# A change to a kernel

A Trainium2 kernel in raw Bass. Each change is traced through the code before it is run; then its result is given, and at the end why.

## The inputs

From the reference program:

~~~python
D_MODEL = 1024
BATCH = 1
SEQ = 256
DEPTH = 2
N_MIXERS = 2
N_META = 16
RMS_EPS = 1e-6
RET_HEADS = 4
RET_QK_DIM = D_MODEL // RET_HEADS
RET_V_DIM = 2 * D_MODEL // RET_HEADS
RET_CHUNK = 128
ROPE_BASE = 10000.0
LRU_WIDTH = D_MODEL
LRU_BLOCKS = 4
LRU_BLOCK_W = LRU_WIDTH // LRU_BLOCKS
LRU_C = 8.0
LRU_CONV_W = 4
LRU_CONV_LEFT = 2
FFN_HIDDEN = 3 * D_MODEL
FFN_CONV_W = 3
FFN_CONV_LEFT = 1
N_RET = (DEPTH + 1) // 2
N_LRU = DEPTH // 2
kernel_name = "hybrid_retention_rglru_convffn_encoder"
_drawn_inputs = setup_inputs
def setup_inputs(seed: int = 0) -> dict:
    key = jax.random.key(seed)
    ks = jax.random.split(key, 20)
    D, R, F, NB, bw = D_MODEL, LRU_WIDTH, FFN_HIDDEN, LRU_BLOCKS, LRU_BLOCK_W
    nrm = jax.random.normal
    a0 = jax.random.uniform(ks[12], (N_LRU, 2, R), jnp.float32, 0.9, 0.999)
    p = a0 ** (1.0 / LRU_C)
    lam = jnp.log(p) - jnp.log1p(-p)
    return {
        "x": nrm(ks[0], (BATCH, SEQ, D), jnp.float32),
        "meta_tokens": nrm(ks[1], (N_META, D), jnp.float32),
        "norm_gains": 1.0 + 0.05 * nrm(ks[2], (DEPTH, 4, D), jnp.float32),
        "ret_w_in": nrm(ks[3], (N_RET, D, 6 * D), jnp.float32) * D ** -0.5,
        "ret_w_out": nrm(ks[4], (N_RET, 2 * D, D), jnp.float32) * (2 * D) ** -0.5,
        "lru_w_in": nrm(ks[5], (N_LRU, D, 2 * R), jnp.float32) * D ** -0.5,
        "lru_conv_w": nrm(ks[6], (N_LRU, LRU_CONV_W, R), jnp.float32) * LRU_CONV_W ** -0.5,
        "lru_conv_b": 0.01 * nrm(ks[7], (N_LRU, R), jnp.float32),
        "lru_w_a": nrm(ks[8], (N_LRU, 2, NB, bw, bw), jnp.float32) * bw ** -0.5,
        "lru_b_a": 0.01 * nrm(ks[9], (N_LRU, 2, R), jnp.float32),
        "lru_w_i": nrm(ks[10], (N_LRU, 2, NB, bw, bw), jnp.float32) * bw ** -0.5,
        "lru_b_i": 0.01 * nrm(ks[11], (N_LRU, 2, R), jnp.float32),
        "lru_lambda": lam,
        "lru_w_out": nrm(ks[13], (N_LRU, R, D), jnp.float32) * R ** -0.5,
        "ffn_w_in": nrm(ks[14], (DEPTH, D, 2 * F), jnp.float32) * D ** -0.5,
        "ffn_conv_w": nrm(ks[15], (DEPTH, FFN_CONV_W, 2 * F), jnp.float32) * FFN_CONV_W ** -0.5,
        "ffn_conv_b": 0.01 * nrm(ks[16], (DEPTH, 2 * F), jnp.float32),
        "ffn_w_out": nrm(ks[17], (DEPTH, F, D), jnp.float32) * F ** -0.5,
    }
def setup_inputs(seed=0):
    import zlib
    import numpy as np
    out = dict(_drawn_inputs(seed))
    spreads = {}
    factors = {'lru_b_a': 45.412, 'lru_b_i': 27.139, 'ffn_conv_b': 3.056}
    for name, (base, spread) in spreads.items():
        noise = np.random.default_rng([zlib.crc32(name.encode()), seed]).standard_normal(out[name].shape)
        drawn = base * np.exp(spread * noise) if base else spread * noise
        out[name] = __import__('jax').numpy.asarray(drawn.astype(out[name].dtype))
    for name, factor in factors.items():
        out[name] = (out[name] * factor).astype(out[name].dtype)
    return out
~~~

## The kernel

This version passes the check below. Parts that the changes do not touch are left out, as marked.

~~~python
from contextlib import ExitStack
import concourse.bass as bass
from concourse import mybir
import numpy as np
F32 = mybir.dt.float32
F16 = mybir.dt.float16
ALU = mybir.AluOpType
ACTF = mybir.ActivationFunctionType
AX_X = mybir.AxisListType.X
P = 128
BANK = 512
EPS = 1e-6
W_SCALE = 2.0 ** 6
A_SCALE = 2.0 ** 4
UNSCALE = 1.0 / (W_SCALE * A_SCALE)
D = 1024
SEQ = 256
META = 16
T = SEQ + META
DT = D // P
HEADS = 4
# ... lines 22 to 27 stand in the diff
DECAY_W = 2 * P + T
KC = 8
CW = 512
SUB = 4
RET_IN = [3 * h for h in range(HEADS)]
RET_OUT = 3 * HEADS
FFN_CHUNKS = 2 * FFN // CW
# ... lines 35 to 45 stand in the diff
ESTIMATE = {which: n + 1 for n, which in enumerate(_order)}
MEAN = {which: n + 1 for n, which in enumerate(w for w in _order if w[0] != "head")}
Y_FFN = [HEADS, HEADS + FFN_CHUNKS + 4]
Y_LRU = HEADS + FFN_CHUNKS
PAR_ROWS = [8 * DT, 88, 4 * FT, 4 * FT, 4 * FT, 4 * FT]
PAR_COL = [0, 0, 88, 88 + 4 * FT, 88 + 8 * FT, 88 + 12 * FT]
# ... lines 52 to 55 left out
def build(nc, x, meta, gains, ret_w_in, ret_w_out, lru_w_in, lru_conv_w, lru_conv_b, lru_w_a, lru_b_a,
# ... lines 57 to 59 left out
    with ctx:
        def sb(name, shape, dt=F32):
            return ctx.enter_context(nc.sbuf_tensor(name, shape, dt))
        def sem(name):
            return ctx.enter_context(nc.semaphore(name))
        stage = [sb(f"stage{s}", [P, KC, CW]) for s in range(2)]
        w_hi = [sb(f"w_hi{s}", [P, KC, CW], F16) for s in range(2)]
        w_lo = [sb(f"w_lo{s}", [P, KC, CW], F16) for s in range(2)]
# ... lines 68 to 71 left out
        a_lo = sb("a_lo", [P, DT, T], F16)
        y_hi = sb("y_hi", [P, FT, T], F16)
        y_lo = sb("y_lo", [P, FT, T], F16)
# ... lines 75 to 81 stand in the diff
        eps_sb = sb("eps_sb", [P, 1])
        est_warm = sb("est_warm", [P, 1])
        rs0 = sb("rs0", [P, T])
# ... lines 85 to 92 left out
        spc = sb("spc", [P, 2, 16])
        work = sb("work", [P, 10 * 4 * T])
        work16 = sb("work16", [P, 14 * T + 6 * BANK], F16)
        off = 0
        def carve(*shape):
            nonlocal off
            n = int(np.prod(shape))
            v = work[:, off:off + n]
            off += n
            if len(shape) == 2:
                v = v.rearrange("p (a b) -> p a b", b=shape[1])
            if len(shape) == 3:
                v = v.rearrange("p (a b c) -> p a b c", b=shape[1], c=shape[2])
            return v
# ... lines 107 to 118 left out
        s_hi = work16[:, 8 * T + 6 * BANK:11 * T + 6 * BANK].rearrange("p (a b) -> p a b", b=T)
        s_lo = work16[:, 11 * T + 6 * BANK:14 * T + 6 * BANK].rearrange("p (a b) -> p a b", b=T)
        off = 0
# ... lines 122 to 146 stand in the diff
        PARAMS = Y + 3
        H_ROW = [X + 2, X + 3, Y + 2, Y + 3]
        GN = X + 3
        def gain(norm, dt):
            return gains_sb[:, norm * DT + dt:norm * DT + dt + 1]
        LC, LB, LBA, LBI, LL = 0, 32, 40, 56, 72
        def lpar(base, i):
            return par[:, base + i:base + i + 1]
# ... lines 155 to 162 left out
        for layer in range(2):
# ... lines 164 to 170 left out
        table_landed = sem("table_landed")
        w_landed = [[sem(f"w_landed{s}_{j}") for j in range(2)] for s in range(2)]
        whi_made = sem("whi_made")
        wlo_made = sem("wlo_made")
        w_used = sem("w_used")
# ... lines 176 to 181 left out
        par_ready = sem("par_ready")
# ... lines 183 to 225 left out
        fylo_made = sem("fylo_made")
        x_out = sem("x_out")
        x_mid = sem("x_mid")
# ... lines 229 to 236 stand in the diff
        gt_out = sem("gt_out")
        gt_gelu = sem("gt_gelu")
        both = sem("both")
# ... lines 240 to 248 left out
        dve_step = sem("dve_step")
        pool_step = sem("pool_step")
        def landed(c):
            gates = sum(g <= c and g % 2 == c % 2 for g in (GW0, GW1))
# ... lines 253 to 258 stand in the diff
            sp.dma_start(ident_sb[:], ident).then_inc(x_landed, 16)
            sp.dma_start(x_in[0:META, 0, :], meta).then_inc(x_landed, 16)
            sp.dma_start(x_in[META:P, 0, :], x[0, 0:P - META, :]).then_inc(x_landed, 16)
            sp.dma_start(x_in[:, 1, :], x[0, P - META:2 * P - META, :]).then_inc(x_landed, 16)
            sp.dma_start(x_in[0:META, 2, :], x[0, 2 * P - META:SEQ, :]).then_inc(x_landed, 16)
            sp.dma_start(*gain_load).then_inc(gain_landed, 16)
            def load(c, pieces, i=0):
                s = c % 2
                for half in range(2):
                    if c >= 2:
                        sp.wait_ge(wlo_made, SUB * (c - 2) + 2 * half + 2 + 2 * SUB * i)
# ... lines 270 to 277 left out
            def load_plain(c, w, k0, n0):
                load(c, lambda half: [(half_slot(c, half), rows(w, k0, half)[:, :, n0:n0 + CW])])
# ... lines 280 to 285 left out
            def load_gates(c, block0):
                def pieces(half):
                    n = block0 + half
                    to = half_slot(c, half).rearrange("p a b -> p (a b)").rearrange(
                        "p (d g k e) -> p d g k e", d=2, g=2, k=2)
                    return [(to[:, d, g, :, :], w[0, d, n].rearrange("(k p) e -> p k e", p=P))
                            for g, w in enumerate((lru_w_a, lru_w_i)) for d in range(2)]
                load(c, pieces)
            wi, wo = ret_w_in[0], ret_w_out[0]
            for h in range(HEADS):
                load_pair(RET_IN[h], wi, h * 2 * P, D + h * 2 * P)
                if h == 0:
                    sp.dma_start(ones_sb[:], ones).then_inc(const_landed, 16)
                    sp.dma_start(rope_sb[:], rope).then_inc(table_landed, 16)
                load_plain(RET_IN[h] + 1, wi, 0, 2 * D + h * HEAD_V)
# ... lines 301 to 325 stand in the diff
                sp.wait_ge(fin_out, b + 1)
                tt, half = b // 2, b % 2
                sp.dma_start(out[0, tt * P:(tt + 1) * P, half * BANK:(half + 1) * BANK],
                             fin[:, tt, half * BANK:(half + 1) * BANK]).then_inc(stored, 16)
            sp.wait_ge(stored, 64)
        @block.scalar
# ... lines 332 to 340 stand in the diff
                if n > 1:
                    act.wait_ge(rs_made, n - 1)
                act.activation(rs0[:, t0:T], ps[:, bank, t0:T], ACTF.Abs_reciprocal_sqrt,
                               bias=eps_sb[:, 0:1]).then_inc(rs_est, 1)
            def load_estimate_table():
                act.activation(est_warm[:], eps_sb[:], ACTF.Abs_reciprocal_sqrt)
            def norm_input(i, t0):
                for dt in range(DT):
                    if i == 0:
                        act.wait_ge(h_in, dt + 1)
                    else:
                        act.wait_ge(h_new, (i - 1) * DT + dt + 1)
                    act.activation(a_hi[:, dt, t0:T], hT[:, dt, t0:T], ACTF.Copy,
                                   scale=gain(2 * i, dt)).then_inc(ahi_made, 1)
                    act.activation(sq[:, dt, t0:T], hT[:, dt, t0:T], ACTF.Square).then_inc(h_sq, 1)
# ... lines 356 to 362 stand in the diff
            act.wait_ge(eps_set, 1)
            load_estimate_table()
# ... lines 365 to 443 left out
            def ffn_chunk(layer, first_in, i, b):
# ... lines 445 to 468 left out
                act.activation(dst, u_y[b][:, :, t0:T], ACTF.Copy).then_inc(yhi_made, 1)
                prep(c + 3, 1, i)
            def ffn_in(layer, first_in):
                prep(first_in + 2, 0)
                prep(first_in + 2, 1)
                for b in range(2):
                    ffn_chunk(layer, first_in, 0, b)
                with act.Fori(1, FFN_CHUNKS // 2) as i:
# ... lines 477 to 554 stand in the diff
            load_estimate_table()
            out_squares(LRU_OUT + 1, 2, 1, T0_LRU_OUT)
# ... lines 557 to 563 left out
            for n in range(2 * FFN_OUT_K):
# ... lines 565 to 568 left out
                            prep(c + 2, q)
                if n == 2 * FFN_OUT_K - 2:
# ... lines 571 to 577 stand in the diff
                            act.wait_ge(fin_sum, b)
                        act.activation(fin_sq, ps[:, (X, Y)[half] + tt, :], ACTF.Square, scale=UNSCALE,
                                       accum_out=fin_s[:, half, tt:tt + 1]).then_inc(fin_sum, 1)
            act.wait_ge(fin_ms, 1)
            act.activation(fin_s[:, 3, :], fin_s[:, 2, :], ACTF.Abs_reciprocal_sqrt, scale=1.0 / D,
                           bias=eps_sb[:, 0:1]).then_inc(fin_est, 1)
        @block.vector
        def _(dve):
            step = [0]
            def mark(ins):
                step[0] += 1
                ins.then_inc(dve_step, 1)
                return step[0]
            def after(n):
                dve.wait_ge(dve_step, n)
            def link(ins):
# ... lines 594 to 603 stand in the diff
                link(dve.tensor_tensor(rs1[:, t0:T], rs0[:, t0:T], rs0[:, t0:T], ALU.mult))
                link(dve.scalar_tensor_tensor(out=rs1[:, t0:T], in0=ps[:, bank, t0:T], scalar=EPS,
                                              in1=rs1[:, t0:T], op0=ALU.add, op1=ALU.mult))
                dve.scalar_tensor_tensor(out=to[:, t0:T], in0=rs1[:, t0:T], scalar=3.0, in1=rs0[:, t0:T],
                                         op0=ALU.subtract, op1=ALU.mult).then_inc(rs_made, 1)
# ... lines 609 to 611 left out
            def norm_low(i, dt, t0):
                dve.wait_ge(ahi_made, i * DT + dt + 1)
# ... lines 614 to 658 left out
            def times_rs(dst, first, t0=0):
                return dve.tensor_tensor(dst[:, :, t0:T], ps[:, first:first + 4, t0:T],
                                         rs_in[:, t0:T].unsqueeze(1).to_broadcast([P, 4, T - t0]), ALU.mult)
# ... lines 662 to 690 left out
            def lru_rates():
# ... lines 692 to 705 left out
                dve.tensor_scalar(spc[:, 1, :], z2, -8.0, None, ALU.mult).then_inc(par_ready, 1)
            cos = rope_sb[:, 0:1, :].to_broadcast([P, 2, T])
            sin = rope_sb[:, 1:2, :].to_broadcast([P, 2, T])
            for h in range(HEADS):
# ... lines 710 to 716 stand in the diff
                dve.tensor_tensor(rot[:, 0], rot[:, 0], rotp[:, 0], ALU.subtract)
                after(prods[3])
                dve.tensor_tensor(rot[:, 1], rot[:, 1], rotp[:, 1], ALU.add).then_inc(rot_done, 1)
                prep(c + 2, 0)
                dve.wait_ge(qkhi_made, h + 1)
# ... lines 722 to 728 stand in the diff
                    rsqrt(rs, GN, 0, ESTIMATE[("head", h - 1)])
                dve.wait_ge(s_up, h + 1)
                for n, (m0, m) in enumerate(TOK_TILES):
                    last = dve.tensor_tensor(sT[0:m, n, :], ps[0:m, X + n, 0:T],
                                             decay_sb[0:m, h, 2 * P - m0:2 * P - m0 + T], ALU.mult)
                last.then_inc(s_dec, 1)
                dve.wait_ge(shi_made, h + 1)
                dve.tensor_tensor(s_lo[:, 0:2, :], sT[:, 0:2, :], s_hi[:, 0:2, :], ALU.subtract)
                dve.tensor_tensor(s_lo[0:META, 2, :], sT[0:META, 2, :], s_hi[0:META, 2, :],
                                  ALU.subtract).then_inc(slo_made, 1)
# ... lines 739 to 742 left out
                for n, (_, m) in enumerate(TOK_TILES):
                    dve.wait_ge(vhi_made, NTT * h + n + 1)
                    last = dve.scalar_tensor_tensor(out=v_lo[0:m, n, :], in0=vs[0:m, n, :],
                                                    scalar=vsum[0:m, n, 1:2], in1=v_hi[0:m, n, :],
                                                    op0=ALU.add, op1=ALU.subtract)
                last.then_inc(vlo_made, 1)
                prep(c + 3, 0)
                if h:
                    head_y(h - 1)
                    head_low(h - 1)
# ... lines 753 to 759 stand in the diff
                for q in range(SUB):
                    prep(c + 4, q)
# ... lines 762 to 778 left out
                    rsqrt_input(1, 0)
            def ffn_chunk(layer, first_in, i, b):
# ... lines 781 to 787 stand in the diff
                dve.wait_ge(mid_tap, n0 + 1)
                order = (2, 3, 0, 1)
                for n in order:
                    dve.scalar_tensor_tensor(
                        out=u_cv[b][:, n, t0 + 1:T], in0=u_in[b][:, n, t0:T - 1],
                        scalar=cnow[b][:, cpar_col(0, n):cpar_col(0, n) + 1],
                        in1=u_cv[b][:, n, t0 + 1:T], op0=ALU.mult, op1=ALU.add).then_inc(left_tap, 1)
                for m, n in enumerate(order):
                    dve.wait_ge(left_tap, 4 * n0 + m + 1)
                    last = dve.scalar_tensor_tensor(
# ... lines 798 to 800 left out
                last.then_inc(conv_done, 1)
                prep(c + 2, 2, i)
                prep(c + 2, 3, i)
            def ffn_in(layer, first_in):
                for b in range(2):
                    ffn_chunk(layer, first_in, 0, b)
                with dve.Fori(1, FFN_CHUNKS // 2) as i:
# ... lines 808 to 818 stand in the diff
                prep(XR1, q)
# ... lines 820 to 828 stand in the diff
                done = {}
                for t in taps:
                    sh = t - LRU_LEFT
                    a, b = max(0, -sh), T - max(0, sh)
                    for n in range(4):
# ... lines 834 to 836 left out
                        last = dve.scalar_tensor_tensor(
# ... lines 838 to 841 left out
                last.then_inc(x_conv, 1)
                dve.wait_ge(xhi_made, k + 1)
                dve.tensor_tensor(xc_lo[k], xc[:, 4 * k:4 * k + 4, :], xc_hi[k],
# ... lines 845 to 871 stand in the diff
                gg = ggel[blk // 2][:, 2 * (blk % 2):2 * (blk % 2) + 2, :]
                dve.wait_ge(both, blk + 1)
                dve.wait_ge(gt_gelu, blk // 2 + 1)
                dve.tensor_tensor(xc[:, two, :], hf[:, two, :], gg, ALU.mult).then_inc(ly_raw, 1)
            def lru_y_low(blk):
                two = slice(2 * blk, 2 * blk + 2)
# ... lines 878 to 911 stand in the diff
            out_scale(2, 1, T0_LRU_OUT)
# ... lines 913 to 951 left out
        def _(pool):
            step = [0]
            def link(ins):
                step[0] += 1
                ins.then_inc(pool_step, 1)
                pool.wait_ge(pool_step, step[0])
            def sum_tiles(signal, n_tiles, t0, ready, n_ready):
                pool.wait_ge(ready, n_ready + 2)
                ins = pool.tensor_tensor(sq_sum[:, t0:T], sq[:, 0, t0:T], sq[:, 1, t0:T], ALU.add)
                for dt in range(2, n_tiles):
                    link(ins)
                    pool.wait_ge(ready, n_ready + dt + 1)
                    ins = pool.tensor_tensor(sq_sum[:, t0:T], sq_sum[:, t0:T], sq[:, dt, t0:T], ALU.add)
# ... lines 965 to 971 left out
            def ffn_chunk(layer, i, b):
# ... lines 973 to 983 left out
                two = bass.ds(4 * i + 2 * b, 2) if dynamic else slice(4 * i + 2 * b, 4 * i + 2 * b + 2)
# ... lines 985 to 996 left out
            pool.wait_ge(par_ready, 1)
            ffn_in(0)
# ... lines 999 to 1018 stand in the diff
        @block.tensor
        def _(pe):
            def three(o, w_h, w_l, x_h, x_l, start, stop):
                pe.matmul(o, w_h, x_h, start=start, stop=False)
                pe.matmul(o, w_h, x_l, start=False, stop=False)
                return pe.matmul(o, w_l, x_h, start=False, stop=stop)
            def chunk(c, banks, xh, xl, k0, t0, first=True, last=True, need=None, i=0, stat=None, bank3=None):
                s = c % 2
                for k in range(KC):
                    if k % 2 == 0:
                        pe.wait_ge(wlo_made, SUB * c + k // 2 + 1 + 2 * SUB * i)
                    if need:
                        need(k0 + k)
                    if stat and k == KC - 1:
                        stat()
                    for n in range(4):
                        if bank3 and k == 0 and n == 3:
                            bank3()
                        col = slice(n * P, (n + 1) * P)
                        mm = three(ps[:, banks + n, t0:T], w_hi[s][:, k, col], w_lo[s][:, k, col],
                                   xh[:, k0 + k, t0:T], xl[:, k0 + k, t0:T],
                                   first and k == 0, last and k == KC - 1)
                    if k % 2 == 1:
                        mm.then_inc(w_used, 1)
# ... lines 1043 to 1135 left out
            def ffn_in(layer, first_in, i_sub):
# ... lines 1137 to 1139 left out
                with pe.Fori(1, FFN_CHUNKS // 2) as i:
                    for b in range(2):
                        pe.wait_ge(u_out, layer * FFN_CHUNKS + b - 1 + 2 * i)
                        chunk(first_in + b, (X, Y)[b], a_hi, a_lo, 0, t0, i=i)
            def gated(layer):
                return lambda k: pe.wait_ge(fylo_made, layer * FFN_CHUNKS + k // 2 + 1)
            ffn_in(0, FFN0_IN, 1)
            for n in range(2 * FFN_OUT_K):
# ... lines 1148 to 1184 stand in the diff
            chunk(LRU_OUT + 1, Y, y_hi, y_lo, 0, T0_LRU_OUT)
            mean_output(2, T0_LRU_OUT)
            ffn_in(1, FFN1_IN, 3)
            pe.wait_ge(u_out, 2 * FFN_CHUNKS)
            for b in range(4):
                tt, half = b // 2, b % 2
                for n in range(4):
                    t0 = META + tt * P
                    mm = pe.transpose(ps[:, H_ROW[b], n * P:(n + 1) * P], hT[:, half * 4 + n, t0:t0 + P],
# ... lines 1194 to 1227 left out
    decay = np.exp(log_gamma[None, :, None] * away[:, None, :]) * d ** -0.5 / A_SCALE
# ... lines 1229 to 1242 left out
~~~

## The check

Each version is built for the chip and then run in the instruction-level simulator with its race detector on. The run must end, and the outputs must be finite and agree with the reference within bounds. A version can fail by a data race, a semaphore race, a deadlock, NaN or inf, wrong values, a read of memory that it has not written, or a refusal by the build. The simulator fills memory that was never written with NaN and refuses most reads of bytes that still belong to an earlier tile. The race detector takes semaphore waits and drains, with what follows from them, as order. Queue order serves between TensorE's matmuls and transposes, except in the row-tile case below; on another engine it does not order a compute instruction's write after an earlier compute instruction's read, whatever the distance. It also counts as data races, when nothing orders them, two engines on one PSUM bank and 32-partition quadrant, reads included; two matmuls from different row tiles of one tiling mode into one bank and quadrant; and two Pool instructions in which different Q7 cores both read or both write the same 16 partitions, the cores being counted from each operand's start partition. A wait on an engine's compute instruction covers its earlier compute instructions. Most reads of SBUF or PSUM bytes last written under another tensor's name are refused, padding included.

## Change 1, to the kernel above

~~~diff
--- before.py
+++ after.py
@@ -22,6 +22,7 @@
 FFN = 3 * D
 FT = FFN // P
 LRU_TAPS, LRU_LEFT = 4, 2
+LRU_BLOCKS = 4
 TOK_TILES = [(0, P), (P, P), (2 * P, T - 2 * P)]
 NTT = len(TOK_TILES)
 HEAD_V = 2 * D // HEADS
@@ -35,11 +36,17 @@
 FFN_OUT_K = FFN // (KC * P)
 FFN0_IN = RET_OUT + 4
 FFN0_OUT = FFN0_IN + FFN_CHUNKS
-LRU = FFN0_OUT + 2 * FFN_OUT_K
-XR0, XR1, GW0, GT0, GW1, GT1, LRU_OUT = range(LRU, LRU + 7)
+GW0, GW1 = FFN0_OUT + FFN_OUT_K, FFN0_OUT + FFN_OUT_K + 1
+XR0, XR1, GT0, GT1, LRU_OUT = range(FFN0_OUT + 2 * FFN_OUT_K + 2, FFN0_OUT + 2 * FFN_OUT_K + 7)
 FFN1_IN = LRU_OUT + 2
 FFN1_OUT = FFN1_IN + FFN_CHUNKS
 CHUNKS = FFN1_OUT + 2 * FFN_OUT_K
+def ffn_out(layer, n):
+    return FFN1_OUT + n if layer else FFN0_OUT + n + (2 if n >= FFN_OUT_K else 0)
+def used(c, q=SUB - 1):
+    return SUB * (c - (2 if c > GW1 else 0)) + q + 1
+def before(c):
+    return c - (4 if c in (GW1 + 1, GW1 + 2) else 2)
 RET_OUT_ORDER = [(0, 0), (0, 1), (1, 0), (1, 1)]
 _order = ([("pre", 0)] + [("head", h) for h in range(HEADS)] + [("post", 0)]
           + [(w, i) for i in (1, 2) for w in ("pre", "post")] + [("pre", 3)])
@@ -75,7 +82,8 @@
         ident_sb = sb("ident_sb", [P, P])
         ones_sb = sb("ones_sb", [P, 2, P])
         rope_sb = sb("rope_sb", [P, 2, T])
-        decay_sb = sb("decay_sb", [P, HEADS, DECAY_W])
+        decay_all = sb("decay_all", [P, 8 * T])
+        decay_sb = decay_all[:, 0:HEADS * DECAY_W].rearrange("p (h j) -> p h j", j=DECAY_W)
         prow = sb("prow", [P, 6, P])
         gains_sb = sb("gains_sb", [P, 8 * DT])
         par = sb("par", [P, PAR_ROWS[1]])
@@ -122,25 +130,34 @@
         u_in = [carve(4, T) for _ in range(2)]
         u_cv = [carve(4, T) for _ in range(2)]
         u_y = [carve(2, T) for _ in range(2)]
-        off = 0
+        n_parts = KC * CW // 2
+        gw_hi, gw_lo = [[work[:, (2 * k + part) * n_parts:(2 * k + part + 1) * n_parts].bitcast(F16)
+                         for k in range(2)] for part in range(2)]
+        off = 4 * n_parts
         xc = carve(DT, T)
-        lr = [carve(2, 2, T) for _ in range(2)]
-        li = [carve(2, 2, T) for _ in range(2)]
-        lth = [carve(2, 2, T) for _ in range(2)]
-        la = [carve(2, 2, T) for _ in range(2)]
-        x_raw = [v.rearrange("p a b c -> p (a b) c") for v in lr]
+        assert off <= 10 * 4 * T
         hf, hb = sq, mT
-        assert off <= 10 * 4 * T
+        def quad(v, n):
+            return v[:, 4 * T * n:4 * T * (n + 1)].rearrange("p (d m t) -> p d m t", d=2, t=T)
+        y_hi_rest, y_lo_rest = [v.rearrange("p a b -> p (a b)")[:, DT * T:3 * DT * T].bitcast(F32)
+                                for v in (y_hi, y_lo)]
+        g0_place, g1_place = work[:, 0:2 * n_parts], work[:, 2 * n_parts:4 * n_parts]
+        hf_flat, hb_flat = [v.rearrange("p a b -> p (a b)") for v in (hf, hb)]
+        lr = [quad(decay_all, 0), quad(y_lo_rest, 0), quad(y_hi_rest, 0), quad(g0_place, 0)]
+        li = [quad(decay_all, 1), quad(y_lo_rest, 1), quad(y_hi_rest, 1), quad(g0_place, 1)]
+        la = [quad(hb_flat, 0), quad(hf_flat, 1), quad(hb_flat, 1), quad(g0_place, 2)]
+        lq = [quad(hf_flat, 0), quad(g1_place, 0), quad(g1_place, 1), quad(g1_place, 2)]
+        x_raw = [y_hi_rest[:, 4 * T * k:4 * T * (k + 1)].rearrange("p (a b) -> p a b", b=T) for k in range(2)]
         regions = [work16[:, k * DT * T:(k + 1) * DT * T] for k in range(2)]
         xc_hi = [v[:, 0:4 * T].rearrange("p (a b) -> p a b", b=T) for v in regions]
         xc_lo = [v[:, 4 * T:8 * T].rearrange("p (a b) -> p a b", b=T) for v in regions]
         ggel = [v.bitcast(F32).rearrange("p (a b) -> p a b", b=T) for v in regions]
+        l_prod = quad(work16[:, 2 * DT * T:3 * DT * T].bitcast(F32), 0)
         g_row = mT.rearrange("p a b -> p (a b)")[:, 0:D]
         fin = sq.rearrange("p a b -> p (a b)")[:, 0:2 * D].rearrange("p (a b) -> p a b", b=D)
         fin_sq = work[:, 0:BANK]
         ps = ctx.enter_context(nc.psum_tensor("ps", [P, 8, BANK], F32))
         X, Y = 0, 4
-        GATE_SETS = [[X, Y, X, Y], [Y, X, Y, X]]
         STAT = X
         STAT_IN = Y + 3
         GAINS = Y + 3
@@ -229,8 +246,11 @@
         x_conv = sem("x_conv")
         xhi_made = sem("xhi_made")
         xlo_made = sem("xlo_made")
+        gates_up = sem("gates_up")
         r_out = sem("r_out")
+        exps = sem("exps")
         rates = sem("rates")
+        half_up = sem("half_up")
         root = sem("root")
         ix_made = sem("ix_made")
         scanned = sem("scanned")
@@ -253,6 +273,8 @@
             return 32 * (c // 2 + 1) + 32 * gates
         def flat(w, c, q):
             return w[c % 2][:, 2 * q:2 * q + 2, :].rearrange("p a b -> p (a b)")
+        def part(w, gw, c, q):
+            return gw[c - GW0][:, 2 * CW * q:2 * CW * (q + 1)] if c in (GW0, GW1) else flat(w, c, q)
         block = ctx.enter_context(nc.Block())
         @block.sync
         def _(sp):
@@ -301,25 +323,26 @@
                 if h == 0:
                     for dst, src in param_loads:
                         sp.dma_start(dst, src).then_inc(par_landed, 16)
-                    sp.dma_start(decay_sb[:], decay).then_inc(table_landed, 16)
+                    sp.dma_start(decay_sb, decay).then_inc(table_landed, 16)
                 load_plain(RET_IN[h] + 2, wi, 0, 4 * D + h * HEAD_V)
             for n, (half, kg) in enumerate(RET_OUT_ORDER):
                 load_plain(RET_OUT + n, wo, kg * KC, half * CW)
-            def load_ffn(layer, first_in, first_out):
+            def load_ffn(layer, first_in):
                 with sp.Fori(0, FFN_CHUNKS // 2) as i:
                     for b in range(2):
                         load_pair(first_in + b, ffn_w_in[layer], b * 2 * P, FFN + b * 2 * P, i)
                 for n in range(2 * FFN_OUT_K):
-                    load_plain(first_out + n, ffn_w_out[layer], (n % FFN_OUT_K) * KC, n // FFN_OUT_K * CW)
-            load_ffn(0, FFN0_IN, FFN0_OUT)
-            for c, n0 in ((XR0, D), (XR1, D + CW), (GW0, None), (GT0, 0), (GW1, None), (GT1, CW)):
-                if n0 is None:
-                    load_gates(c, 0 if c == GW0 else 2)
-                else:
-                    load_plain(c, lru_w_in[0], 0, n0)
+                    if (layer, n) == (0, FFN_OUT_K):
+                        load_gates(GW0, 0)
+                        load_gates(GW1, 2)
+                    load_plain(ffn_out(layer, n), ffn_w_out[layer], (n % FFN_OUT_K) * KC,
+                               n // FFN_OUT_K * CW)
+            load_ffn(0, FFN0_IN)
+            for c, n0 in ((XR0, D), (XR1, D + CW), (GT0, 0), (GT1, CW)):
+                load_plain(c, lru_w_in[0], 0, n0)
             for half in range(2):
                 load_plain(LRU_OUT + half, lru_w_out[0], 0, half * CW)
-            load_ffn(1, FFN1_IN, FFN1_OUT)
+            load_ffn(1, FFN1_IN)
             sp.wait_ge(h_new, 3 * DT)
             sp.dma_start(g_row, gains[1, 3, :].partition_broadcast(P)).then_inc(g_row_landed, 16)
             for b in range(4):
@@ -332,9 +355,11 @@
         def _(act):
             def prep(c, q, i=0):
                 act.wait_ge(w_landed[c % 2][q // 2], landed(c) + 32 * i)
-                if c >= 2:
-                    act.wait_ge(w_used, SUB * (c - 2) + q + 1 + 2 * SUB * i)
-                act.activation(flat(w_hi, c, q), flat(stage, c, q), ACTF.Copy,
+                if c in (GW0, GW1):
+                    act.wait_ge(fylo_made, FFN_CHUNKS)
+                elif c >= 2:
+                    act.wait_ge(w_used, used(before(c), q) + 2 * SUB * i)
+                act.activation(part(w_hi, gw_hi, c, q), flat(stage, c, q), ACTF.Copy,
                                scale=W_SCALE).then_inc(whi_made, 1)
             def estimate(bank, t0, up, n_up, n):
                 act.wait_ge(up, n_up)
@@ -356,7 +381,7 @@
             def estimate_input(i, t0):
                 estimate(STAT_IN, t0, ms_up, MEAN[("pre", i)], ESTIMATE[("pre", i)])
             def out_squares(c, i, half, t0):
-                act.wait_ge(w_used, SUB * (c + 1))
+                act.wait_ge(w_used, used(c))
                 for n in range(4):
                     act.activation(sq[:, half * 4 + n, t0:T], ps[:, (X, Y)[half] + n, t0:T], ACTF.Square,
                                    scale=UNSCALE).then_inc(m_sq, 1)
@@ -477,78 +502,62 @@
                     for b in range(2):
                         ffn_chunk(layer, first_in, i, b)
             ffn_in(0, FFN0_IN)
-            for n in range(2 * FFN_OUT_K - 1):
-                if n == FFN_OUT_K:
-                    out_squares(FFN0_OUT + FFN_OUT_K - 1, 1, 0, 0)
+            for c in range(FFN0_OUT + 2, XR0 + 1):
+                if c == ffn_out(0, 2 * FFN_OUT_K - 1):
+                    out_squares(ffn_out(0, FFN_OUT_K - 1), 1, 0, 0)
                 for q in range(SUB):
-                    if (n, q) not in ((0, 0), (0, 1)):
-                        prep(FFN0_OUT + n + 2, q)
+                    if (c, q) not in ((FFN0_OUT + 2, 0), (FFN0_OUT + 2, 1)):
+                        prep(c, q)
             load_estimate_table()
-            out_squares(LRU - 1, 1, 1, 0)
+            out_squares(ffn_out(0, 2 * FFN_OUT_K - 1), 1, 1, 0)
             estimate(STAT, 0, ms_up, MEAN[("post", 1)], ESTIMATE[("post", 1)])
             norm_input(2, 0)
             for q in range(SUB):
                 prep(XR1, q)
                 if q == 1:
                     estimate_input(2, 0)
-            act.wait_ge(par_ready, 2)
             for k, c in ((0, XR0), (1, XR1)):
                 prep(c + 2, 0)
-                act.wait_ge(x_out, k + 1)
-                for n in range(4):
-                    j = 4 * k + n
-                    last = act.activation(xc[:, j, :], x_raw[k][:, n, :], ACTF.Identity,
-                                          scale=lpar(LC, LRU_LEFT * DT + j), bias=lpar(LB, j))
-                last.then_inc(x_mid, 1)
                 prep(c + 2, 1)
                 act.wait_ge(x_conv, k + 1)
                 act.activation(xc_hi[k], xc[:, 4 * k:4 * k + 4, :], ACTF.Copy).then_inc(xhi_made, 1)
                 prep(c + 2, 2)
                 prep(c + 2, 3)
-            def lru_y(blk):
+            for n in range(2 * LRU_BLOCKS):
+                blk, d, s = n // 2, n % 2, (X, Y)[n % 2]
+                act.wait_ge(gates_up, n + 1)
+                for to, base, first in ((lr, LBA, s), (li, LBI, s + 2)):
+                    for m in range(2):
+                        last = act.activation(to[blk][:, d, m, :], ps[:, first + m, 0:T], ACTF.Sigmoid,
+                                              scale=UNSCALE, bias=lpar(base, d * DT + 2 * blk + m))
+                last.then_inc(r_out, 1)
+            for blk in range(LRU_BLOCKS):
+                act.wait_ge(r_out, 2 * blk + 2)
+                pairs = [(d, m, d * DT + 2 * blk + m) for d in range(2) for m in range(2)]
+                for d, m, j in pairs:
+                    last = act.activation(la[blk][:, d, m, :], lr[blk][:, d, m, :], ACTF.Exp,
+                                          scale=spc[:, 1, j:j + 1])
+                last.then_inc(exps, 1)
+                act.wait_ge(exps, blk + 1)
+                for d, m, j in pairs:
+                    last = act.activation(lr[blk][:, d, m, :], lr[blk][:, d, m, :], ACTF.Tanh,
+                                          scale=spc[:, 0, j:j + 1])
+                last.then_inc(rates, 1)
+            for blk in range(LRU_BLOCKS):
+                act.wait_ge(rates, blk + 1)
+                act.activation(lq[blk], lr[blk], ACTF.Sqrt).then_inc(root, 1)
+            for q in range(SUB):
+                prep(LRU_OUT, q)
+            for k in range(2):
+                act.wait_ge(gt_out, k + 1)
+                act.activation(ggel[k], ggel[k], ACTF.Gelu_apprx_tanh, scale=-0.5 * UNSCALE).then_inc(gt_gelu, 1)
+                if k == 0:
+                    for q in range(SUB):
+                        prep(LRU_OUT + 1, q)
+            for blk in range(LRU_BLOCKS):
                 act.wait_ge(ly_raw, blk + 1)
                 act.activation(y_hi[:, 2 * blk:2 * blk + 2, :], xc[:, 2 * blk:2 * blk + 2, :],
                                ACTF.Copy).then_inc(yhi_made, 1)
-            for k, c in ((0, GW0), (1, GW1)):
-                for q in range(SUB):
-                    blk, d, s = 2 * k + q // 2, q % 2, GATE_SETS[k][q]
-                    act.wait_ge(w_used, SUB * c + q + 1)
-                    if blk == 1:
-                        act.wait_ge(x_conv, 2)
-                    if blk >= 2:
-                        act.wait_ge(scanned, 2 * (blk - 2) + d + 1)
-                    for m in range(2):
-                        act.activation(lr[blk % 2][:, d, m, :], ps[:, s + m, 0:T], ACTF.Sigmoid,
-                                       scale=UNSCALE, bias=lpar(LBA, d * DT + 2 * blk + m))
-                    for m in range(2):
-                        last = act.activation(li[blk % 2][:, d, m, :], ps[:, s + 2 + m, 0:T], ACTF.Sigmoid,
-                                              scale=UNSCALE, bias=lpar(LBI, d * DT + 2 * blk + m))
-                    last.then_inc(r_out, 1)
-                    prep(c + 2, q)
-                if k == 1:
-                    lru_y(0)
-                    lru_y(1)
-                prep(c + 3, 0)
-                act.wait_ge(r_out, SUB * (k + 1))
-                for blk in (2 * k, 2 * k + 1):
-                    pairs = [(d, m, d * DT + 2 * blk + m) for d in range(2) for m in range(2)]
-                    for d, m, j in pairs:
-                        act.activation(lth[blk % 2][:, d, m, :], lr[blk % 2][:, d, m, :], ACTF.Tanh,
-                                       scale=spc[:, 0, j:j + 1])
-                    for d, m, j in pairs:
-                        last = act.activation(la[blk % 2][:, d, m, :], lr[blk % 2][:, d, m, :], ACTF.Exp,
-                                              scale=spc[:, 1, j:j + 1])
-                    last.then_inc(rates, 1)
-                act.wait_ge(rates, 2 * k + 2)
-                for blk in (2 * k, 2 * k + 1):
-                    for d in range(2):
-                        act.activation(lr[blk % 2][:, d], lth[blk % 2][:, d], ACTF.Sqrt).then_inc(root, 1)
-                for q in range(1, SUB):
-                    prep(c + 3, q)
-                act.wait_ge(gt_out, k + 1)
-                act.activation(ggel[k], ggel[k], ACTF.Gelu_apprx_tanh, scale=-0.5 * UNSCALE).then_inc(gt_gelu, 1)
-            lru_y(2)
-            lru_y(3)
             for q in range(SUB):
                 prep(LRU_OUT + 2, q)
             out_squares(LRU_OUT, 2, 0, T0_LRU_OUT)
@@ -571,7 +580,7 @@
                     load_estimate_table()
                 if n in (FFN_OUT_K, 2 * FFN_OUT_K - 1):
                     half = n // FFN_OUT_K - (n == FFN_OUT_K)
-                    act.wait_ge(w_used, SUB * (FFN1_OUT + (half + 1) * FFN_OUT_K))
+                    act.wait_ge(w_used, used(FFN1_OUT + (half + 1) * FFN_OUT_K - 1))
                     for tt in range(2):
                         b = 2 * half + tt
                         if b:
@@ -594,10 +603,12 @@
                 after(mark(ins))
             def prep(c, q, i=0):
                 dve.wait_ge(whi_made, SUB * c + q + 1 + 2 * SUB * i)
-                if c >= 2:
-                    dve.wait_ge(w_used, SUB * (c - 2) + q + 1 + 2 * SUB * i)
-                dve.scalar_tensor_tensor(out=flat(w_lo, c, q), in0=flat(stage, c, q), scalar=W_SCALE,
-                                         in1=flat(w_hi, c, q), op0=ALU.mult,
+                if c in (GW0, GW1):
+                    dve.wait_ge(fylo_made, FFN_CHUNKS)
+                elif c >= 2:
+                    dve.wait_ge(w_used, used(before(c), q) + 2 * SUB * i)
+                dve.scalar_tensor_tensor(out=part(w_lo, gw_lo, c, q), in0=flat(stage, c, q),
+                                         scalar=W_SCALE, in1=part(w_hi, gw_hi, c, q), op0=ALU.mult,
                                          op1=ALU.subtract).then_inc(wlo_made, 1)
             def rsqrt(to, bank, t0, n):
                 dve.wait_ge(rs_est, n)
@@ -710,7 +721,7 @@
                 c = RET_IN[h]
                 qk = ps[:, X:X + 4, 0:T].rearrange("p (g x) t -> p x g t", x=2)
                 rot = rotq.rearrange("p (g x) t -> p x g t", x=2)
-                dve.wait_ge(w_used, SUB * (c + 1))
+                dve.wait_ge(w_used, used(c))
                 prods = [mark(dve.tensor_tensor(to, qk[:, x], by, ALU.mult)) for to, x, by in (
                     (rot[:, 0], 0, cos), (rotp[:, 0], 1, sin), (rot[:, 1], 1, cos), (rotp[:, 1], 0, sin))]
                 after(prods[1])
@@ -722,7 +733,7 @@
                 dve.tensor_tensor(qk_lo, rotq, qk_hi, ALU.subtract).then_inc(qklo_made, 1)
                 prep(c + 2, 1)
                 prep(c + 2, 2)
-                dve.wait_ge(w_used, SUB * (c + 2))
+                dve.wait_ge(w_used, used(c + 1))
                 times_rs(vT, Y).then_inc(v_out, 1)
                 prep(c + 2, 3)
                 if h:
@@ -753,7 +764,7 @@
                 else:
                     parameters()
                 prep(c + 3, 1)
-                dve.wait_ge(w_used, SUB * (c + 3))
+                dve.wait_ge(w_used, used(c + 2))
                 times_rs(gT, X).then_inc(g_out, 1)
                 prep(c + 3, 2)
                 prep(c + 3, 3)
@@ -781,7 +792,7 @@
                 t0 = ffn_first(layer)
                 c, s = first_in + b, (X, Y)[b]
                 n0 = layer * FFN_CHUNKS + b + 2 * i
-                dve.wait_ge(w_used, SUB * (c + 1) + 2 * SUB * i)
+                dve.wait_ge(w_used, used(c) + 2 * SUB * i)
                 times_rs(u_in[b], s, t0).then_inc(u_out, 1)
                 prep(c + 2, 0, i)
                 prep(c + 2, 1, i)
@@ -808,11 +819,11 @@
                     for b in range(2):
                         ffn_chunk(layer, first_in, i, b)
             ffn_in(0, FFN0_IN)
-            for n in range(2 * FFN_OUT_K - 1):
-                if n == FFN_OUT_K:
+            for c in range(FFN0_OUT + 2, XR0 + 1):
+                if c == ffn_out(0, 2 * FFN_OUT_K - 1):
                     out_scale(1, 0, 0)
                 for q in range(SUB):
-                    prep(FFN0_OUT + n + 2, q)
+                    prep(c, q)
             out_scale(1, 1, 0)
             residual(1, 0)
             for q in range(SUB):
@@ -820,9 +831,9 @@
                 if q == 1:
                     rsqrt_input(2, 0)
             for k, c in ((0, XR0), (1, XR1)):
+                dve.wait_ge(w_used, used(c))
+                times_rs(x_raw[k], (X, Y)[k]).then_inc(x_out, 1)
                 prep(c + 2, 0)
-                dve.wait_ge(w_used, SUB * (c + 1))
-                times_rs(x_raw[k], (X, Y)[k]).then_inc(x_out, 1)
                 prep(c + 2, 1)
                 dve.wait_ge(x_mid, k + 1)
                 taps = [t for t in range(LRU_TAPS) if t != LRU_LEFT]
@@ -845,27 +856,22 @@
                                   ALU.subtract).then_inc(xlo_made, 1)
                 prep(c + 2, 2)
                 prep(c + 2, 3)
-            def lru_v(blk, d):
-                t_, v = lth[blk % 2][:, d], la[blk % 2][:, d]
-                link(dve.tensor_scalar(v, v, 0.5, 0.5, ALU.mult, ALU.add))
-                dve.wait_ge(root, 2 * blk + d + 1)
-                link(dve.scalar_tensor_tensor(out=t_, in0=t_, scalar=1.0, in1=v, op0=ALU.add, op1=ALU.mult))
-                link(dve.scalar_tensor_tensor(out=v, in0=t_, scalar=2.0, in1=v, op0=ALU.subtract,
+            def lru_v(blk):
+                dve.wait_ge(half_up, blk + 1)
+                link(dve.scalar_tensor_tensor(out=l_prod, in0=lr[blk], scalar=1.0, in1=la[blk], op0=ALU.add,
                                               op1=ALU.mult))
-                return mark(dve.tensor_scalar(t_, v, -2.0, -1.0, ALU.mult, ALU.add))
-            def lru_scan(blk, d, rate):
-                a, v, u = lth[blk % 2][:, d], la[blk % 2][:, d], li[blk % 2][:, d]
-                dve.wait_ge(ix_made, 2 * blk + d + 1)
-                after(rate)
-                link(dve.scalar_tensor_tensor(out=u, in0=v, scalar=-2.0, in1=u, op0=ALU.mult, op1=ALU.mult))
-                for m in range(2):
-                    j = 2 * blk + m
-                    if d == 0:
-                        last = dve.tensor_tensor_scan(hf[:, j, :], a[:, m, :], u[:, m, :], 0.0,
-                                                      ALU.mult, ALU.add)
-                    else:
-                        last = dve.tensor_tensor_scan(hb[:, j, ::-1], a[:, m, ::-1], u[:, m, ::-1], 0.0,
-                                                      ALU.mult, ALU.add)
+                link(dve.scalar_tensor_tensor(out=la[blk], in0=l_prod, scalar=2.0, in1=la[blk],
+                                              op0=ALU.subtract, op1=ALU.mult))
+            def lru_scan(blk):
+                dve.wait_ge(ix_made, blk + 1)
+                mark(dve.tensor_scalar(lr[blk], la[blk], -2.0, -1.0, ALU.mult, ALU.add))
+                link(dve.scalar_tensor_tensor(out=li[blk], in0=la[blk], scalar=-2.0, in1=li[blk],
+                                              op0=ALU.mult, op1=ALU.mult))
+                for d, h in ((0, hf), (1, hb)):
+                    for m in range(2):
+                        way = slice(None, None, 1 - 2 * d)
+                        last = dve.tensor_tensor_scan(h[:, 2 * blk + m, way], lr[blk][:, d, m, way],
+                                                      li[blk][:, d, m, way], 0.0, ALU.mult, ALU.add)
                 last.then_inc(scanned, 1)
             def lru_y(blk):
                 two = slice(2 * blk, 2 * blk + 2)
@@ -878,34 +884,30 @@
                 dve.wait_ge(yhi_made, Y_LRU + blk + 1)
                 dve.tensor_tensor(y_lo[:, two, :], xc[:, two, :], y_hi[:, two, :],
                                   ALU.subtract).then_inc(ylo_made, 1)
-            for k, c in ((0, GW0), (1, GW1)):
-                for q in range(SUB):
-                    prep(c + 2, q)
-                if k == 1:
-                    for blk in (0, 1):
-                        lru_y(blk)
-                    for blk in (0, 1):
-                        lru_y_low(blk)
-                prep(c + 3, 0)
-                dve.wait_ge(rates, 2 * k + 1)
-                v = {}
-                for blk in (2 * k, 2 * k + 1):
-                    dve.wait_ge(rates, blk + 1)
-                    for d in range(2):
-                        v[blk, d] = lru_v(blk, d)
-                prep(c + 3, 1)
-                for d in range(2):
-                    lru_scan(2 * k, d, v[2 * k, d])
-                prep(c + 3, 2)
-                dve.wait_ge(w_used, SUB * (c + 2))
-                times_rs(ggel[k], (X, Y)[k]).then_inc(gt_out, 1)
-                for d in range(2):
-                    lru_scan(2 * k + 1, d, v[2 * k + 1, d])
-                prep(c + 3, 3)
-            for blk in (2, 3):
-                lru_y(blk)
-            for blk in (2, 3):
-                lru_y_low(blk)
+            lru_v(0)
+            lru_v(1)
+            dve.wait_ge(w_used, used(GT0))
+            times_rs(ggel[0], X).then_inc(gt_out, 1)
+            lru_v(2)
+            lru_v(3)
+            for q in range(SUB):
+                prep(LRU_OUT, q)
+            lru_scan(0)
+            lru_scan(1)
+            dve.wait_ge(w_used, used(GT1))
+            times_rs(ggel[1], Y).then_inc(gt_out, 1)
+            lru_y(0)
+            lru_scan(2)
+            lru_y(1)
+            lru_y_low(0)
+            lru_scan(3)
+            lru_y_low(1)
+            for q in range(SUB):
+                prep(LRU_OUT + 1, q)
+            lru_y(2)
+            lru_y(3)
+            lru_y_low(2)
+            lru_y_low(3)
             for q in range(SUB):
                 prep(LRU_OUT + 2, q)
             out_scale(2, 0, T0_LRU_OUT)
@@ -999,20 +1001,27 @@
             sum_output(1, 0)
             sum_input(2, 0)
             for k in range(2):
-                for blk in (2 * k, 2 * k + 1):
-                    for d in range(2):
-                        u = li[blk % 2][:, d]
-                        pool.wait_ge(r_out, 2 * blk + d + 1)
-                        link(pool.tensor_tensor(u, u, xc[:, 2 * blk:2 * blk + 2, :], ALU.mult))
-                for blk in (2 * k, 2 * k + 1):
-                    for d in range(2):
-                        u = li[blk % 2][:, d]
-                        pool.wait_ge(root, 2 * blk + d + 1)
-                        pool.tensor_tensor(u, u, lr[blk % 2][:, d], ALU.mult).then_inc(ix_made, 1)
-                for blk in (2 * k, 2 * k + 1):
-                    two = slice(2 * blk, 2 * blk + 2)
-                    pool.wait_ge(scanned, 2 * blk + 2)
-                    pool.tensor_tensor(hf[:, two, :], hf[:, two, :], hb[:, two, :], ALU.add).then_inc(both, 1)
+                pool.wait_ge(x_out, k + 1)
+                for n in range(4):
+                    j = 4 * k + n
+                    last = pool.tensor_scalar(xc[:, j, :], x_raw[k][:, n, :], lpar(LC, LRU_LEFT * DT + j),
+                                              lpar(LB, j), ALU.mult, ALU.add)
+                last.then_inc(x_mid, 1)
+            for n in range(2 * LRU_BLOCKS):
+                blk, d = n // 2, n % 2
+                u = li[blk][:, d]
+                pool.wait_ge(r_out, n + 1)
+                link(pool.tensor_tensor(u, u, xc[:, 2 * blk:2 * blk + 2, :], ALU.mult))
+            for blk in range(LRU_BLOCKS):
+                pool.wait_ge(rates, blk + 1)
+                pool.tensor_scalar(la[blk], la[blk], 0.5, 0.5, ALU.mult, ALU.add).then_inc(half_up, 1)
+            for blk in range(LRU_BLOCKS):
+                pool.wait_ge(root, blk + 1)
+                pool.tensor_tensor(li[blk], li[blk], lq[blk], ALU.mult).then_inc(ix_made, 1)
+            for blk in range(LRU_BLOCKS):
+                two = slice(2 * blk, 2 * blk + 2)
+                pool.wait_ge(scanned, blk + 1)
+                pool.tensor_tensor(hf[:, two, :], hf[:, two, :], hb[:, two, :], ALU.add).then_inc(both, 1)
             sum_output(2, T0_LRU_OUT)
             sum_input(3, T0_LRU_OUT)
             ffn_in(1)
@@ -1148,37 +1157,34 @@
                 half, kg = divmod(n, FFN_OUT_K)
                 if kg == 0:
                     pe.wait_ge(u_out, FFN_CHUNKS - 1 + half)
-                chunk(FFN0_OUT + n, (X, Y)[half], y_hi, y_lo, kg * KC, 0, kg == 0, kg == FFN_OUT_K - 1,
+                chunk(ffn_out(0, n), (X, Y)[half], y_hi, y_lo, kg * KC, 0, kg == 0, kg == FFN_OUT_K - 1,
                       need=gated(0) if half == 0 else None)
             mean_output(1, 0)
-            def lru_gates(k, c, free):
-                s = c % 2
-                wh = w_hi[s].rearrange("p a b -> p (a b)").rearrange("p (q g k e) -> p q g k e", q=4, g=2, k=2)
-                wl = w_lo[s].rearrange("p a b -> p (a b)").rearrange("p (q g k e) -> p q g k e", q=4, g=2, k=2)
+            def lru_gates(k, free):
+                wh, wl = [v[k].rearrange("p (q g k e) -> p q g k e", q=4, g=2, k=2) for v in (gw_hi, gw_lo)]
                 for q in range(4):
                     b2 = 2 * (q // 2)
-                    pe.wait_ge(wlo_made, SUB * c + q + 1)
                     signal, n = free[q]
                     pe.wait_ge(signal, n)
                     for g in range(2):
                         for m in range(2):
                             for kk in range(2):
                                 col = slice(m * P, (m + 1) * P)
-                                mm = three(ps[:, GATE_SETS[k][q] + 2 * g + m, 0:T], wh[:, q, g, kk, col],
+                                mm = three(ps[:, (X, Y)[q % 2] + 2 * g + m, 0:T], wh[:, q, g, kk, col],
                                            wl[:, q, g, kk, col], xc_hi[k][:, b2 + kk, :],
                                            xc_lo[k][:, b2 + kk, :], kk == 0, kk == 1)
-                    mm.then_inc(w_used, 1)
+                    mm.then_inc(gates_up, 1)
             chunk(XR0, X, a_hi, a_lo, 0, 0, need=normed(2), stat=mean_input(2, 0))
             chunk(XR1, Y, a_hi, a_lo, 0, 0, bank3=stat_in_read(2))
             pe.wait_ge(xlo_made, 1)
-            lru_gates(0, GW0, [(x_out, 1), (x_out, 2), (r_out, 1), (r_out, 2)])
-            pe.wait_ge(r_out, 3)
+            lru_gates(0, [(x_out, 1), (x_out, 2), (r_out, 1), (r_out, 2)])
+            pe.wait_ge(xlo_made, 2)
+            lru_gates(1, [(r_out, 3), (r_out, 4), (r_out, 5), (r_out, 6)])
+            pe.wait_ge(r_out, 7)
             chunk(GT0, X, a_hi, a_lo, 0, 0)
-            pe.wait_ge(xlo_made, 2)
-            lru_gates(1, GW1, [(r_out, 4), (gt_out, 1), (r_out, 5), (r_out, 6)])
-            pe.wait_ge(r_out, 7)
+            pe.wait_ge(r_out, 8)
             chunk(GT1, Y, a_hi, a_lo, 0, 0)
-            pe.wait_ge(r_out, 8)
+            pe.wait_ge(gt_out, 1)
             chunk(LRU_OUT, X, y_hi, y_lo, 0, T0_LRU_OUT,
                   need=lambda k: pe.wait_ge(ylo_made, HEADS + k // 2 + 1))
             pe.wait_ge(gt_out, 2)
~~~

### Trace

1. Hunks in order.
- Constants: FFN0_OUT = 28, GW0 = 31, GW1 = 32, `ffn_out(0, n)` = 28, 29, 30, 33, 34, 35, XR0..LRU_OUT = 36..40. FFN1_IN stays 42. `used` and `before` are new.
- `decay_all` is [P, 2176], viewed as `decay_sb`.
- Carving: `gw_hi`, `gw_lo`, `xc` in `work`; `lr`, `li`, `la`, `lq`, `x_raw`, `l_prod` alias `decay_all`, `y_hi`, `y_lo`, `sq`, `mT`, `work`, `work16`.
- New semaphores `gates_up`, `exps`, `half_up`; helper `part`.
- SP: the gate loads move between chunks 30 and 33.
- ACT: `prep`, `out_squares`, the LRU section; the `par_ready` wait and the mid tap are removed.
- DVE: `prep`, the `w_used` counts, `lru_v`, `lru_scan`, a new order.
- Pool: gains the mid tap and the 0.5 step.
- PE: `lru_gates` signals `gates_up` and loses its `wlo_made` wait.

2. Do the counts hold? Chunks 0..30 bring `w_used` to 124 and the gates add nothing, so chunk 33 ends at 128, and `used(33)` = 4·31+4 = 128. `prep(33)` reuses slot 1 and waits on chunk 29; `prep(34)` on 30; `prep(35)` on 33. `wlo_made` still counts 31 and 32, so the SP and `chunk` waits keep their form. `landed` takes the gates by parity. In the layer-0 loop the highest chunk prepared is 17+3+10 = 30, below GW0. The body of `load` is left out.

3. Do the views fit? `n_parts` = 2048, so the gate weights take `work[0:8192]` and `xc` ends at 10368 ≤ 10880. Decay needs 4·528 = 2112 ≤ 2176. `y_hi_rest` is 16T halves, or 8T floats, two quads, at byte 4352. Three quads are 3264 ≤ 4096. `l_prod` ends at 6528 ≤ 6880. SBUF grows by 256 bytes.

4. Gate weights overwrite `u_in`, `u_cv`, `u_y` (`work[0:5440]`). Both `prep`s hold `wait_ge(fylo_made, FFN_CHUNKS)`, the last step of the last FFN chunk; its producer is in lines left out. ACT and DVE have finished issuing their own `ffn_in(0, ...)` by then, so no cycle appears in the printed lines. Is the PE read still ordered without its own wait? `chunk(33)` waits for `wlo_made` ≥ 133, which covers the gate increments 125..132 on DVE, and each of those followed `whi_made`.

5. The removed `act.wait_ge(par_ready, 2)` guarded `spc` and `par`. The call to `lru_rates` is left out, but no call stands in the printed DVE code after `x_conv`, and a call after the LRU section would have hung the passing version. ACT's `wait_ge(x_conv, k + 1)` therefore covers it. Pool reads `lpar` after `par_ready` 1 and `x_out`.

6. `x_raw` sits in `y_hi` tiles 8..23. DVE writes it after `used(36)`, when the matmuls of chunk 35 that read `y_hi` are complete; the Trainium skill, "TensorE: Matmul & The Clock Gate", states that matmuls start and end in program order. `lr[2]` and `li[2]` overwrite it at n = 4, after `gates_up` 5, which follows `xlo_made` 2, the DVE taps, and through `x_mid` 2 the Pool reads. `lr[1]` in `y_lo` and `lr[0]` over the decay table follow the same chain. The later `y_hi`, `y_lo` writes touch tiles 0..7 only.

7. `lr[3]`, `li[3]` land on GW0's weights at n = 6, after `gates_up` 7; those weights were read by groups 1..4. `la[3]` comes later. `lq[1..3]` land on GW1's weights after `rates`, which follow ACT's wait on `gates_up` 8. Both overwrites are closed by those waits.

8. `la[0]` is `hb` tiles 0..3, `la[1]` is `hf` 4..7, `la[2]` is `hb` 4..7, `lq[0]` is `hf` 0..3. The earlier readers of `sq` and `mT` (`sum_input(2, 0)`, `residual(1, 0)`) precede `x_mid` and `x_conv` on their engines. Do the scans destroy live data?
- Scan 0 writes tiles 0, 1. `ix_made` 1 ends Pool's read of `lq[0]`, and the `link` after `mark` waits for both readers of `la[0]`.
- Scan 1 writes tiles 2, 3, already free.
- Scan 2 writes 4, 5; `la[1]` was read under scan 1's `link`, `la[2]` under its own.
- Scan 3 writes 6, 7 and reads only `g0_place`.

9. In-place chains. Exp reads `lr`, and Tanh overwrites it after `wait_ge(exps, blk + 1)`. Sqrt waits on `rates`. DVE reads `lr` after `half_up` and overwrites it after `ix_made`, which follows `root`. Both `lru_v` instructions are linked, so the single `l_prod` is safe between blocks. Pool's first multiply of `li` is linked before the second. `lru_y` overwrites `xc` after `both`, which covers Pool's `xc` reads. `ggel[0]` overwrites `xc_hi[0]`, `xc_lo[0]` after `used(38)`, later on PE than the gate matmuls.

10. PSUM. Groups alternate X, Y. Group 1 waits `x_out` 1, group 2 `x_out` 2, group n ≥ 3 waits `r_out` n−2, the ACT read of the same banks. GT0 writes X after `r_out` 7 (n = 6, X), GT1 writes Y after `r_out` 8, chunk 40 writes X after `gt_out` 1, chunk 41 after `gt_out` 2. DVE's read of X for `ggel[0]` cannot meet ACT's last read of X, since GT0 lies between them.

11. Is there a wait cycle? `lru_v(0)` needs `half_up` 1, hence `r_out` 8, which needs only `xlo_made` 2 from DVE. ACT's `prep(40)` needs `used(38)` and a load released by `wlo_made` of chunk 38, both available. ACT's `prep(41)` needs `used(39)`, from PE after `r_out` 8. `gt_out` 2 comes after scan 1, which needs roots already issued. `lru_y_low(0)` needs `yhi_made` from ACT, reached after the second Gelu and `ly_raw` 1, both earlier in DVE's order. PE's chunk 41 needs DVE's `prep(41)`, issued after `lru_y_low(1)` without depending on PE's chunk 40. Every wait is met.

12. Values. With v = 0.5·exp + 0.5 and t the Tanh, the old code formed (t+1)·v, then v′ = (that − 2)·v, a = −2v′ − 1, u = −2v′·i·x·√t. The new lines form the same terms. `way` is step 1 for d = 0 and −1 for d = 1. `part` slices 1024 halves per q, matching the q axis of `wh`, and n = 4k+q gives blk = n//2, d = q%2, as loaded.

13. Legality. All new Pool operands are in SBUF and start at partition 0, so each Q7 core keeps its own partitions; the two pointer scalars are both fp32. `lr[blk]`, `la[blk]`, `l_prod` have three contiguous free dims on `scalar_tensor_tensor`; the Trainium skill does not say how many this instruction takes, so a refusal there stays possible but is not shown.

14. No fault was found that is certain or shown possible by the printed lines. The riskiest new access is scan 2's write over `la[1]` and `la[2]`, closed by the `link` in `lru_scan`; next is the gate-weight write over the FFN buffers, closed by the `fylo_made` wait. The remaining risks are an operand-shape refusal and an ordering that rests on lines left out. The version is expected to pass.

Verdict before the run: it passes the check (chance of passing: 80 in 100).

### Result

The version passed the check.

## Why change 1 passed

A near version failed with a data race:

~~~text
RaceCondition: Single-core race (core 0)
WRITE(work16) without proper synchronization with prior op READ(work16) which is DVE instruction #539, but this WRITE is only synchronized with DVE instructions through #538.
Prior Instruction I-2497 : DVE TensorScalarPtr wait:S[dve_step]>=91 out=[dt.float32@mT_set:[[2176, 128], [1, 1088]]] in=[dt.float32@work16_set+2176:[[3440, 128], [1, 1088]], 2, dt.float32@mT_set:[[2176, 128], [1, 1088]]] op0=AluOpType.subtract reverse0=False op1=AluOpType.mult reverse1=False apply_transpose=False is_tensor_scalar_addr=False is_scalar_tensor_tensor=True is_tensor_tensor_scan=False negate_second_output=False  update:S[dve_step]++1
[cut]
~~~

From that version to this one:

~~~diff
--- before.py
+++ after.py
@@ -249,4 +249,5 @@
         gates_up = sem("gates_up")
         r_out = sem("r_out")
+        exps = sem("exps")
         rates = sem("rates")
         half_up = sem("half_up")
@@ -535,5 +536,8 @@
                 pairs = [(d, m, d * DT + 2 * blk + m) for d in range(2) for m in range(2)]
                 for d, m, j in pairs:
-                    act.activation(la[blk][:, d, m, :], lr[blk][:, d, m, :], ACTF.Exp, scale=spc[:, 1, j:j + 1])
+                    last = act.activation(la[blk][:, d, m, :], lr[blk][:, d, m, :], ACTF.Exp,
+                                          scale=spc[:, 1, j:j + 1])
+                last.then_inc(exps, 1)
+                act.wait_ge(exps, blk + 1)
                 for d, m, j in pairs:
                     last = act.activation(lr[blk][:, d, m, :], lr[blk][:, d, m, :], ACTF.Tanh,
@@ -857,10 +861,9 @@
                 link(dve.scalar_tensor_tensor(out=l_prod, in0=lr[blk], scalar=1.0, in1=la[blk], op0=ALU.add,
                                               op1=ALU.mult))
-                return mark(dve.scalar_tensor_tensor(out=la[blk], in0=l_prod, scalar=2.0, in1=la[blk],
-                                                     op0=ALU.subtract, op1=ALU.mult))
-            def lru_scan(blk, v):
+                link(dve.scalar_tensor_tensor(out=la[blk], in0=l_prod, scalar=2.0, in1=la[blk],
+                                              op0=ALU.subtract, op1=ALU.mult))
+            def lru_scan(blk):
                 dve.wait_ge(ix_made, blk + 1)
-                after(v)
-                rate = mark(dve.tensor_scalar(lr[blk], la[blk], -2.0, -1.0, ALU.mult, ALU.add))
+                mark(dve.tensor_scalar(lr[blk], la[blk], -2.0, -1.0, ALU.mult, ALU.add))
                 link(dve.scalar_tensor_tensor(out=li[blk], in0=la[blk], scalar=-2.0, in1=li[blk],
                                               op0=ALU.mult, op1=ALU.mult))
@@ -882,19 +885,21 @@
                 dve.tensor_tensor(y_lo[:, two, :], xc[:, two, :], y_hi[:, two, :],
                                   ALU.subtract).then_inc(ylo_made, 1)
-            v = [lru_v(blk) for blk in (0, 1)]
+            lru_v(0)
+            lru_v(1)
             dve.wait_ge(w_used, used(GT0))
             times_rs(ggel[0], X).then_inc(gt_out, 1)
-            v += [lru_v(blk) for blk in (2, 3)]
+            lru_v(2)
+            lru_v(3)
             for q in range(SUB):
                 prep(LRU_OUT, q)
-            lru_scan(0, v[0])
-            lru_scan(1, v[1])
+            lru_scan(0)
+            lru_scan(1)
             dve.wait_ge(w_used, used(GT1))
             times_rs(ggel[1], Y).then_inc(gt_out, 1)
             lru_y(0)
-            lru_scan(2, v[2])
+            lru_scan(2)
             lru_y(1)
             lru_y_low(0)
-            lru_scan(3, v[3])
+            lru_scan(3)
             lru_y_low(1)
             for q in range(SUB):
~~~

The tightest place is `l_prod`, one scratch view in `work16` that serves all four blocks. In `lru_v` the first instruction writes `l_prod` and the second reads it; `lru_v(1)` follows `lru_v(0)` at once and writes it again.

The near version ended `lru_v` with `return mark(...)`, which increments `dve_step` but does not wait. The message names that reader: in `work16_set+2176`, 1088 floats, scalar 2, subtract then mult, out to `mT`. Offset 2176 floats is `2 * DT * T` halves, the start of `l_prod`, and `mT` at offset 0 is `la[0]`, so this is block 0. The write was ordered only through DVE #538, the `link` of the first instruction, and not after #539. The writer's line is cut; it is likely the first instruction of `lru_v(1)`.

The deciding rule is the check's: outside TensorE, queue order does not order a write after an earlier read. Here `link(dve.scalar_tensor_tensor(out=la[blk], in0=l_prod, scalar=2.0, ...))` waits on that reader before the next write.

The near version also lacked `act.wait_ge(exps, blk + 1)` between Exp's read of `lr` and Tanh's in-place write. There too only queue order stood between the read and the write, though no message shows it. The Trainium skill, "VectorE: DVE Perf Modes", measures a read after a write on one engine, not this case, so harm on a chip is open.

The trace in hindsight. The forecast was right. Step 9 decided it: "Both `lru_v` instructions are linked, so the single `l_prod` is safe between blocks". Step 14 ranked scan 2 and the gate weights as riskiest, while the near version broke at `l_prod`. One sentence of step 6 is too wide: "The later `y_hi`, `y_lo` writes touch tiles 0..7 only" holds for the LRU section, but the layer-1 FFN fills all 24 tiles again, over the places of `lr[1]`, `li[1]`, `lr[2]` and `li[2]`; the trace did not follow that order, and the pass settles it for the check. Steps 2, 4 and 5 rested on left-out lines: part of `load`, the producer of `fylo_made`, and the place of the `lru_rates` call. The pass settles these for the check, and also step 13's doubt: the build took the quad operands, which the message prints as one run of 1088 elements.

To carry over. When a change gives several blocks one scratch buffer, or makes an instruction overwrite what the previous one on its engine reads, find a wait on the last reader before the next write; an increment that nobody waits on until later orders nothing.
